# A change to a kernel

A Trainium2 kernel in raw Bass. Each change is traced through the code before it is run; then its result is given, and at the end why.

## The inputs

From the reference program:

~~~python
D_MODEL = 1024
BATCH = 1
SEQ = 256
DEPTH = 2
N_MIXERS = 2
N_META = 16
N_HEADS = 16
QK_NOPE_DIM = 64
QK_ROPE_DIM = 32
QK_HEAD_DIM = QK_NOPE_DIM + QK_ROPE_DIM
V_HEAD_DIM = 64
Q_LORA_RANK = 384
KV_LORA_RANK = 256
ROPE_THETA = 10000.0
Q_BLOCK = 128
POOL_WINDOWS = (2, 4, 8, 16)
N_POOL_GROUPS = len(POOL_WINDOWS)
POOL_GROUP_DIM = D_MODEL // N_POOL_GROUPS
D_FF = 2816
CONV_WIDTH = 3
NORM_EPS = 1e-6
N_MLA_LAYERS = len(range(0, DEPTH, N_MIXERS))
N_POOL_LAYERS = DEPTH - N_MLA_LAYERS
DEPTH_2 = 1
GLA_HEADS = 4
GLA_DK = 64
GLA_DV = 128
GLA_QK_DIM = GLA_HEADS * GLA_DK
GLA_V_DIM = GLA_HEADS * GLA_DV
GATE_RANK = 16
GATE_NORMALIZER = 16.0
CHUNK = 64
CONV_DIM = 512
IN_SPLITS = (GLA_QK_DIM, GLA_QK_DIM, GLA_V_DIM, GLA_V_DIM, GATE_RANK, CONV_DIM, CONV_DIM, CONV_DIM)
IN_DIM = sum(IN_SPLITS)
MIX_DIM = GLA_V_DIM + CONV_DIM
FFN_HIDDEN = int(math.ceil(8 * D_MODEL / 3 / 256) * 256)
PLE_DIM = 256
_drawn_inputs = setup_inputs
def setup_inputs(seed=0):
    out = dict(first_inputs(seed))
    for name, value in second_inputs(seed + 1).items():
        if name != "x":
            out[name + "_2"] = value
    return out
def setup_inputs(seed=0):
    import zlib
    import numpy as np
    out = dict(_drawn_inputs(seed))
    spreads = {}
    factors = {'ffn_conv_b': 4.541, 'b_gate_2': 7.221, 'gn_g_2': 7.096, 'ln2_g_2': 3.187, 'ln3_g_2': 8.0}
    for name, (base, spread) in spreads.items():
        noise = np.random.default_rng([zlib.crc32(name.encode()), seed]).standard_normal(out[name].shape)
        drawn = base * np.exp(spread * noise) if base else spread * noise
        out[name] = __import__('jax').numpy.asarray(drawn.astype(out[name].dtype))
    for name, factor in factors.items():
        out[name] = (out[name] * factor).astype(out[name].dtype)
    return out
~~~

## The kernel

This version passes the check below. Parts that the changes do not touch are left out, as marked.

~~~python
from contextlib import ExitStack
import numpy as np
import concourse.bass as bass
from concourse import mybir
F32 = mybir.dt.float32
F32R = mybir.dt.float32r
BF16 = mybir.dt.bfloat16
I32 = mybir.dt.int32
ALU = mybir.AluOpType
ACT = mybir.ActivationFunctionType
AX = mybir.AxisListType.X
BY_SQRT = ("a0", "cq", "ck", "a1", "post0", "f0", "fpost0", "post1", "fpost1", "out")
LOOPED = ("e", "fpost0", "fpost1")
P = 128
D = 1024
DC = D // P
META, SEQ = 16, 256
T1 = META + SEQ
HISTORY = 2
FF = 2816
FC = FF // P
NH, NOPE, ROPE, VD = 16, 64, 32, 64
# ... lines 23 to 32 left out
SCALE = float(NOPE + ROPE) ** -0.5
# ... lines 34 to 41 left out
SLOT = 24 * P
# ... lines 43 to 47 left out
NORM_BANK, R_BANK = 6, 7
# ... lines 49 to 51 left out
PIECES = DC // 2
# ... lines 53 to 88 left out
FIRST_UNIT, FIRST_BLOCK, UNITS, BLOCKS = {}, {}, [], []
# ... lines 90 to 108 left out
    first = n
# ... lines 110 to 127 left out
    def step(self, name=None):
        self.n += 1
        if name is not None:
            self.marks[name] = (self.engine, self.n, self.label if self.i is not None else None)
        return self.sem, 1
    def now(self):
        return self.sem, self.n if self.i is None else self.i * self.stride + self.n
def program(nc, dram, marks, final):
    ctx = ExitStack()
    with ctx:
# ... lines 138 to 142 left out
        def done(name, i=None):
            engine, n, loop = marks.get(name, ("scalar", 1, None))
            stride = marks.get(("stride", engine, loop), 1)
            if final and name not in marks:
                raise KeyError(name)
            if isinstance(i, tuple):
                i, n = i[0], n - i[1] * stride
            return step_sems[engine], n if i is None else i * stride + n
        products = sem("products")
        high_parts, low_parts_v, low_parts_g = sem("high_parts"), sem("low_parts_v"), sem("low_parts_g")
        freed = {"v": sem("freed_v"), "a": sem("freed_a")}
        loaded = [sem("weights_loaded_0"), sem("weights_loaded_1")]
        tables_in, ident_in = sem("tables_in"), sem("ident_in")
        h_in = [sem(f"h_in_{c}") for c in range(PIECES)]
        pieces_in = [sem(f"first_unit_in_{c}") for c in range(PIECES - 1)]
        gains_in = sem("first_gains_in")
# ... lines 159 to 163 left out
        raw = [sb(f"raw{s}", [P, SLOT]) for s in range(2)]
        wh = [sb(f"w_high{s}", [P, SLOT], F32R) for s in range(2)]
        wl = [sb(f"w_low{s}", [P, SLOT], F32R) for s in range(2)]
# ... lines 167 to 171 left out
        uh = sb("u_high", [P, DC, T1], F32R)
        ul = sb("u_low", [P, DC, T1], F32R)
        acc = sb("acc", [P, 1, 3 * P])
        sq = sb("sq", [P, 2, 3 * P])
# ... lines 176 to 189 left out
        Q = sb("q_heads", [P, NH, T1], stack=mla)
        K = sb("k_heads", [P, NH, T1], stack=mla)
# ... lines 192 to 231 left out
        bank = [ctx.enter_context(nc.psum_tensor(f"bank{b}", [P, 512], F32)) for b in range(8)]
        latent_sq = [sq[:, 0, 0:T1], sq[:, 1, 0:T1]] + [m[:, c, :] for c in (5, 6, 7)]
        def post1_square(c):
            return pool_sq[:, c, :]
        def first_blocks(t, k, n):
            x = t[:, 0:3 * 8 * P].rearrange("p (k c) -> p k c", k=k)
            return x[:, :, 0:n * P], x[:, :, n * P:8 * P]
        def whole(n):
            return p_raw
# ... lines 241 to 246 stand in the diff
            return UNITS[n]["first"] + UNITS[n]["blocks"]
        def first_pieces():
            w = UNITS[0]["tiles"] * P // PIECES
            return [slice(p * w, (p + 1) * w) for p in range(PIECES)]
        @block.sync
        def _(sp):
# ... lines 253 to 259 stand in the diff
                sp.wait_ge(high_parts, n - 1)
                sp.wait_ge(low_parts_v, n - 1)
                if shared:
                    sp.wait_ge(low_parts_g, n - 1)
            def q_rope_out(q4):
                sp.wait_ge(*done(f"q rope {q4}"))
                sp.wait_ge(freed["v"], BLOCKS[FIRST_BLOCK["uqr"] + q4]["freed"])
                for j in range(4):
                    for at, c in ((64, q4), (96, 4 + q4)):
                        sp.dma_start(Q[at:at + 32, 4 * q4 + j, :], m[32 * j:32 * j + 32, c, :])\
                            .then_inc(q_rope_in[q4], 16)
            for name, units, tiles, _, _ in STREAM:
                n0, cols, src = FIRST_UNIT[name], tiles * P, dram["w_" + name]
                if units < 8:
                    for u in range(units):
                        n = n0 + u
                        if n == 0:
                            continue
                        if n >= 2:
                            slot_free(n, pool_share(n - 2))
                        dst, from_ = raw[n % 2][:, 0:cols], src[u, :, :]
                        if name == "dkr":
                            dst = dst.rearrange("p (k c) -> p k c", c=P)
                            from_ = from_.rearrange("p (k c) -> p k c", c=2 * P)[:, :, 64:64 + P]
                        if name == "uqr":
                            dst = dst.rearrange("p (k c) -> p k c", c=P)
                            from_ = from_.rearrange("p (k s c) -> p k s c", s=2, c=P)[:, :, 0, :]
                        sp.dma_start(dst, from_).then_inc(loaded[n % 2], 16)
                        if name == "uv":
                            sp.wait_ge(*done("k rope full"))
                            sp.dma_start(K[64:P, :, :], kr[64:P, :].unsqueeze(1).to_broadcast([64, NH, T1]))\
                                .then_inc(k_rope_in, 16)
# ... lines 292 to 296 left out
                        if n == 1:
                            for dst, src_ in ((par[:, DC:NPAR], dram["par"][:, DC:NPAR]),
                                              (rope[:, :, :], dram["rope"]), (cmask[:, :], dram["cmask"])):
                                sp.dma_start(dst, src_).then_inc(tables_in, 16)
                else:
                    apart = 4 if not pool_share(n0 + 2) else 2 if not pool_share(n0 - 1) else 0
                    for u in range(apart):
                        slot_free(n0 + u, pool_share(n0 + u - 2))
                        sp.dma_start(raw[(n0 + u) % 2][:, 0:cols], src[u, :, :]).then_inc(loaded[(n0 + u) % 2], 16)
                    with sp.Fori(0, (units - apart) // 2) as i:
                        for k in range(apart, apart + 2):
                            n = 2 * i + (n0 + k)
                            slot_free(n, pool_share(n0 + k - 2))
                            sp.dma_start(raw[(n0 + k) % 2][:, 0:cols], src[2 * i + k, :, :])\
                                .then_inc(loaded[(n0 + k) % 2], 16)
                if name == "down0":
                    sp.wait_ge(*done("att out 7 low"))
                    sp.dma_start(wm[:, :, :], dram["window_means"]).then_inc(tables_in, 16)
                    sp.dma_start(p_raw, dram["w_pproj"][0, :, :]).then_inc(p_weights_in, 16)
                    sp.wait_ge(*done(f"x full 0 {FC}"))
                    sp.dma_start(cv[:, :, 0:SEQ], dram["p_t"]).then_inc(p_in, 16)
                if name == "down1":
                    sp.wait_ge(*done("post1 sums"))
                    sp.dma_start(lmask[:, :, :], dram["lmask"]).then_inc(tables_in, 16)
                    sp.dma_start(wgu[:, :], dram["wgu"]).then_inc(tables_in, 16)
            for c in range(0, DC, 2):
                sp.wait_ge(*done(f"final {c + 1}"))
                sp.dma_start(dram["out"][:, c:c + 2, :], m[:, c:c + 2, 0:SEQ]).then_inc(out_written, 16)
            sp.wait_ge(out_written, 16 * DC // 2)
# ... lines 326 to 340 left out
        def _(pe):
            S = Steps("tensor", step_sems["tensor"], marks)
            def parts_ready(n, i=None):
                at = n + 1 if i is None else 2 * i + (n + 1)
                pe.wait_ge(high_parts, at)
                pe.wait_ge(low_parts_v, at)
                if pool_share(n):
                    pe.wait_ge(low_parts_g, at)
# ... lines 349 to 359 left out
            def unit(n, T, xs, chunk_ready=None, middle=None, i=None, order=None, first_low=None, between={}):
                U = UNITS[n]
                nb, kc = U["blocks"], U["tiles"] // U["blocks"]
                if first_low is not None:
                    pe.wait_ge(*done(first_low))
                elif n > 0:
                    parts_ready(n, i)
                for b in range(nb):
                    bank_free(U["first"] + b, i, 2 * nb)
                for at, k in enumerate(order or range(kc)):
                    high_ready, low_ready = chunk_ready if isinstance(chunk_ready, tuple) else (chunk_ready, None)
                    if high_ready is not None:
                        high_ready(k)
                    if middle is not None and at == kc // 2:
                        middle()
                    if first_low is not None and k * nb * P == first_half(n):
                        parts_ready(n)
                    if at in between:
                        between[at]()
                    out = [bank[BLOCKS[U["first"] + b]["bank"]][:, 0:T] for b in range(nb)]
                    if low_ready is not None:
                        for b in range(nb):
                            hi, lo = weights(n, k * nb + b)
                            nc.tensor.matmul(out[b], hi, xs[0][:, k, 0:T], start=at == 0, stop=False)
                            nc.tensor.matmul(out[b], lo, xs[0][:, k, 0:T], start=False, stop=False)
                        low_ready(k)
                    for b in range(nb):
                        hi, lo = weights(n, k * nb + b)
                        if low_ready is not None:
                            last = nc.tensor.matmul(out[b], hi, xs[1][:, k, 0:T], start=False, stop=at == kc - 1)
                        else:
                            last = three(out[b], hi, lo, xs[0][:, k, 0:T], xs[1][:, k, 0:T], at == 0, at == kc - 1)
                        if at == kc - 1:
                            last.then_inc(products, 1)
            def whole_unit(n, T, h_ready):
                U = UNITS[n]
# ... lines 396 to 399 left out
                for k in range(kc):
                    h_ready(k)
                    for b in range(nb):
                        tile = slice((k * nb + b) * P, (k * nb + b + 1) * P)
                        last = nc.tensor.matmul(bank[BLOCKS[U["first"] + b]["bank"]][:, 0:T], whole(n)[:, tile], h[:, k, 0:T],
                                                start=k == 0, stop=k == kc - 1)
                        if k == kc - 1:
                            last.then_inc(products, 1)
# ... lines 408 to 412 left out
                    nc.tensor.matmul(bank[BLOCKS[b]["bank"]][:, 0:T1], whole(n)[:, 0:P], whole(n)[:, 0:T1], start=True, stop=True)
            def blocks_in_turn(n, T, operands, kc, first_low=None, first=0, middle=None, between={}):
                U = UNITS[n]
                if first_low is not None:
                    pe.wait_ge(*done(first_low))
                for b in range(U["blocks"]):
# ... lines 419 to 430 left out
                    last.then_inc(products, 1)
            def norm_sums(name, after, squares, last_chunk=False, over_what=None, late=(DC - 1,)):
                n, sums = len(squares), bank[NORM_BANK]
                what = over_what or [OVER_D] * n
                pe.wait_ge(*done(*after) if isinstance(after, tuple) else done(after))
                if over_what is not None:
                    nc.tensor.matmul(sums[:, 0:n], eps_w[:, :], ones[:, 0:n], start=True, stop=False,
                                     skip_group_check=True)
                for c, x in enumerate(squares):
                    last = nc.tensor.matmul(sums[0:x.shape[1], c:c + 1], x, over[:, what[c]:what[c] + 1],
                                            start=over_what is None and c == 0,
                                            stop=not last_chunk and c == n - 1, skip_group_check=True)
                for k in late if last_chunk else ():
                    if k == DC - 1:
                        last_sums(name, n)
                    else:
                        chunk_sums(name, n, k)
                if not last_chunk:
                    last.then_inc(*S.step(f"{name} sums"))
            def chunk_sums(name, n, k):
                pe.wait_ge(*done(f"{name} sq {k}"))
# ... lines 452 to 460 left out
            def norm_rows(name, outs, first=0, signal=None):
                pe.wait_ge(*done(f"{name} inverse"))
                w = norm_height(name)
                for c, out in enumerate(outs):
                    unit_rows = ident if name in BY_SQRT else row_ident
                    last = nc.tensor.matmul(out, ny[0:w, first + c:first + c + 1].to_broadcast([w, P]),
                                            unit_rows[0:w, 0:out.shape[1]], start=True, stop=True)
                last.then_inc(*S.step(signal or f"{name} rows"))
# ... lines 469 to 473 left out
                    nc.tensor.matmul(bank[BLOCKS[b]["bank"]][:, 0:T1], wh[n % 2][:, 0:P], wh[n % 2][:, 0:T1],
                                     start=True, stop=True)
# ... lines 476 to 482 left out
                    nc.tensor.matmul(bank[BLOCKS[b]["bank"]][:, 0:P], ones[:, :], ones[:, :], start=True, stop=True)
            def token_rows(b, n, at=0):
                return [bank[b][:, at + t0:at + t0 + w] for t0, w in token_tiles(n)]
            def latent_rows(b, at=0):
                return [bank[b][:, at + t0:at + t0 + n] for t0, n in TILES]
            def u_ready(name):
                def wait(c):
                    i, k = (c // 2, c % 2) if name == "e" and c < DC - 2 else (None, c)
                    pe.wait_ge(*done(f"{name} u high {k}", i))
                    pe.wait_ge(*done(f"{name} u low {k}", i))
                return wait
# ... lines 494 to 496 left out
            def squares(a, n):
                return [acc[:, a, t0:t0 + w] for t0, w in token_tiles(n)]
            def ffn_up(l, T, sums_name):
                n0 = FIRST_UNIT[f"up{l}"]
                us = (uh, ul)
                if l == 0:
                    whole_unit(n0, T, lambda k: pe.wait_ge(*done(f"f0 h {k}")))
                else:
                    unit(n0, T, us, high_then_low(sums_name))
                norm_sums(sums_name, f"{sums_name} acc {DC - 2}", squares(0, T), True)
                unit(n0 + 1, T, us, p_products_kept if l == 1 else u_ready("f0") if l == 0 else None, lambda: norm_rows(sums_name, token_rows(R_BANK, T)),
                     first_low=f"{sums_name} next low" if l < 2 else None)
                with pe.Fori(0, (FC - 2) // 2) as i:
                    for k in range(2):
                        unit(n0 + 2 + k, T, us, i=i)
            def ffn_down(l, T):
# ... lines 513 to 517 left out
                unit(n0, T, (xh, xl), x_ready)
                unit(n0 + 1, T, (xh, xl), first_low=f"first high {l} {FC - 1} low" if l < 2 else None)
                ahead = 2 if l < 2 else 0
                with pe.Fori(0, (DC - 2 - ahead) // 2) as i:
                    for k in range(2):
                        unit(n0 + 2 + k, T, (xh, xl), i=i)
                if l < 2:
                    name, n = f"fpost{l}", -(-T // P)
                    unit(n0 + DC - 2, T, (xh, xl))
                    unit(n0 + DC - 1, T, (xh, xl), None,
                         lambda: norm_sums(name, (f"{name} acc 1", (DC - 4) // 2), squares(0, T), True, late=(DC - 2,)))
                    keep_busy_early(n0 + DC)
                    last_sums(name, n)
                    keep_busy(n0 + DC, 4)
            pe.wait_ge(*done("ones"))
            for _ in range(16):
# ... lines 534 to 551 stand in the diff
                nc.tensor.matmul(sums[:, 0:3], eps_w[:, :], ones[:, 0:3], start=True, stop=False, skip_group_check=True)
                for i, (t0, nt_) in enumerate(TILES):
# ... lines 554 to 560 stand in the diff
                u_ready("c")(k)
            blocks_in_turn(FIRST_UNIT["uqn"], T1, lambda b, k: (lat_h[:, k, :], lat_l[:, k, :]), QC,
                           "uqn first low", 3, between={5: lambda: latent_sums("ck", QC, OVER_KV), 7: lambda: norm_rows("ck", latent_rows(NORM_BANK, P))})
            blocks_in_turn(FIRST_UNIT["uqr"], T1, lambda b, k: (lat_h[:, k, :], lat_l[:, k, :]), QC)
            for k in range(QC, QC + KC):
                u_ready("c")(k)
            blocks_in_turn(FIRST_UNIT["uk"], T1, lambda b, k: (lat_h[:, QC + k, :], lat_l[:, QC + k, :]), KC)
            def token_values(i):
                n = FIRST_UNIT["uv"]
                half, (q0, nq) = i // 3, QT[i % 3]
# ... lines 571 to 573 left out
                for k in range(KC):
                    at = slice(k * D + half * 512, k * D + half * 512 + 512)
                    toks = slice(q0, q0 + nq)
                    nc.tensor.matmul(out, lat_h[:, QC + k, toks], wh[n % 2][:, at], start=k == 0, stop=False)
                    nc.tensor.matmul(out, lat_h[:, QC + k, toks], wl[n % 2][:, at], start=False, stop=False)
                    last = nc.tensor.matmul(out, lat_l[:, QC + k, toks], wh[n % 2][:, at],
                                            start=False, stop=k == KC - 1)
                last.then_inc(products, 1)
            def head_scores(g):
# ... lines 583 to 587 left out
                for out, last_keys, (q0, nq) in ((X[0:96, 0:96], X[0:96, 0:96], QT[0]),
                                                 (X[0:96, 96:288], X[0:96, 192:288], QT[1]),
                                                 (Y[0:80, 0:T1], Y[0:80, 192:T1], QT[2])):
                    nc.tensor.matmul(out, Q[:, g, q0:q0 + nq], K[:, g, 0:q0 + nq], start=True, stop=False,
# ... lines 592 to 635 left out
            def out_chunks(chunks):
                n = FIRST_UNIT["wo"]
                for k in chunks:
# ... lines 639 to 642 left out
                    for b in range(2):
# ... lines 644 to 646 left out
                        if k == DC - 1:
                            last.then_inc(products, 1)
# ... lines 649 to 666 left out
            blocks_in_turn(n + 3, T1, lambda b, k: (uh[:, k, :], ul[:, k, :]), DC,
                           middle=lambda: norm_sums("post0", f"post0 acc {DC - 3}", squares(0, T1), True, late=(DC - 2,)))
# ... lines 669 to 726 left out
                    last = nc.tensor.matmul(bank[BLOCKS[b]["bank"]][:, t0:t0 + WIN_COLS[t]],
                                            pz[0:nt_, t, c * P:(c + 1) * P],
                                            wm[0:nt_, g, WIN_AT[t]:WIN_AT[t] + WIN_COLS[t]],
                                            start=t == 0, stop=t == len(QT) - 1, skip_group_check=True)
# ... lines 731 to 842 left out
            for u in range(4):
                unit(FIRST_UNIT["wout"] + u, T, (xh, xl), mix_ready if u == 0 else None,
                     first_low="second output unit low" if u == 1 else None)
# ... lines 846 to 852 left out
            blocks_in_turn(n + 3, T, lambda b, k: (uh[:, k, 0:T], ul[:, k, 0:T]), DC,
                           middle=lambda: norm_sums("out", f"out acc {DC - 5}", squares(0, T), True, late=()))
# ... lines 855 to 861 left out
        def _(act):
            S = Steps("scalar", step_sems["scalar"], marks)
            def high(n, i=None, first=None, middle=None):
                cols, U = UNITS[n]["tiles"] * P, UNITS[n]
                at = 16 * (n // 2 + 1)
                act.wait_ge(loaded[n % 2], at if i is None else 16 * i + at)
                if n >= 2:
                    at = through(n - 2)
                    act.wait_ge(products, at if i is None else i * 2 * UNITS[n - 2]["blocks"] + at)
                split = first_half(n) if first else 0
                if first:
                    nc.scalar.activation(wh[n % 2][:, 0:split], raw[n % 2][:, 0:split], ACT.Copy).then_inc(*S.step(first))
                if middle:
                    middle()
                nc.scalar.activation(wh[n % 2][:, split:cols], raw[n % 2][:, split:cols], ACT.Copy).then_inc(high_parts, 1)
            def whole_half(n, gain):
                act.wait_ge(loaded[n % 2], 16 * (n // 2 + 1))
                act.wait_ge(products, through(n - 2))
                width = UNITS[n]["blocks"] * P
                for k in range(DC // 2):
                    cs = slice(k * width, (k + 1) * width)
                    nc.scalar.activation(whole(n)[:, cs], raw[n % 2][:, cs], ACT.Copy, scale=pcol(gain, k))\
                        .then_inc(*((high_parts, 1) if k == DC // 2 - 1 else S.step()))
            def block_done(b, i=None, stride=0):
                act.wait_ge(products, b + 1 if i is None else i * stride + (b + 1))
            def square(name, c, src, T, sem_and_1, k=None, i=None):
                if name in SQUARES_IN_M:
                    nc.scalar.activation(m[:, c, 0:T], src, ACT.Square).then_inc(*sem_and_1)
                    return
                if i is not None and name != "e":
                    act.wait_ge(*done(f"{name} acc {k}", (i, 1)))
                elif i is not None:
                    pass
                elif c >= 2 and name in LOOPED:
                    act.wait_ge(*done(f"{name} acc {c % 2}", (DC - 4) // 2))
                elif c >= 2:
                    act.wait_ge(*done(f"{name} acc {c - 2}"))
                nc.scalar.activation(sq[:, (c if k is None else k) % 2, 0:T], src, ACT.Square).then_inc(*sem_and_1)
            def rms(name, n):
                act.wait_ge(*done(f"{name} sums"))
                w = norm_height(name)
                nc.scalar.activation(nt[0:w, 0:n], bank[NORM_BANK][0:w, 0:n], ACT.Sqrt).then_inc(*S.step(f"{name} rms"))
            def load_table(func):
                nc.scalar.activation(warm[:, :], ident[:, 0:1], func).then_inc(*S.step())
            def u_high(name, c, T, t0, gain, k=None, i=None):
                label = c if k is None else k
                if i is not None:
                    act.wait_ge(*done(f"{name} acc {k}", (i, 1)))
                nc.scalar.activation(uh[:, c, 0:T], h[:, c, t0:t0 + T], ACT.Copy, scale=pcol(gain, c))\
                    .then_inc(*S.step(f"{name} u high {label}"))
                square(name, c, h[:, c, t0:t0 + T], T, S.step(f"{name} sq {label}"), k, i)
            def post(name, c, n, b, gain, k=None, i=None, stride=0):
# ... lines 914 to 917 left out
                nc.scalar.activation(m[:, c, 0:T], src, ACT.Copy, scale=pcol(gain, c)).then_inc(freed["a"], 1)
            def ffn_up(l, T, conv, skip=0):
                n0, b0 = FIRST_UNIT[f"up{l}"], FIRST_BLOCK[f"up{l}"]
                def x_high(turn_, j):
                    k, i = turn_
                    act.wait_ge(*done(f"x full {l} {k}", i))
                    nc.scalar.activation(xh[:, j, 0:T], xf[:, 0:T], ACT.Copy).then_inc(*S.step(f"x high {l} {k}"))
                def turn(j, place, before):
                    k, i = place
                    n = n0 + (j if i is None else 2 + int(k[1]))
                    U = UNITS[n]
                    def conv_parts():
                        if before is not None:
                            act.wait_ge(*done(f"x full {l} {k}", i))
                        for hf in range(2):
                            B = BLOCKS[U["first"] + hf]
                            act.wait_ge(freed["v"], B["freed"] if i is None else 4 * i + B["freed"])
                            nc.scalar.activation(cv[:, hf, 0:T], ur[:, hf, 2 + skip:2 + skip + T], ACT.Identity,
                                                 bias=pcol(f"cb{l}", hf * FC + j),
                                                 scale=pcol(f"cw{l}", (2 * 2 + hf) * FC + j))\
# ... lines 938 to 944 left out
                    middle = (conv_parts if i is None and j == FC - 1 else None) if conv else None if k == 0 else lambda: silu(n, i, k)
                    high(n + 2, i, f"first high {l} {k}", middle=middle)
                    if conv and middle is None:
# ... lines 948 to 958 left out
            def ffn_down(l):
# ... lines 960 to 963 left out
                    for k in range(2):
                        post(f"fpost{l}", 2 * i + k, n0 + k, b0 + k, f"ffn_post{l}", k, i, 2)
                        high(n0 + k + 2, i)
                    S.leave((DC - 2) // 2)
                for c in range(DC - 2, DC):
                    post(f"fpost{l}", c, n0 + c, b0 + c, f"ffn_post{l}")
                    if c == DC - 1:
                        rms(f"fpost{l}", 3 if l == 0 else 2)
                    high(n0 + c + 2)
# ... lines 973 to 991 stand in the diff
            high(n + 2)
            def latent_squares(js):
                for j in js:
                    b = FIRST_BLOCK["dq"] + j
                    act.wait_ge(freed["v"], BLOCKS[b]["freed"])
                    nc.scalar.activation(latent_sq[j], m[:, j, :], ACT.Square).then_inc(*S.step(f"latent sq {j}"))
            def latents_high(js):
                for j in js:
                    act.wait_ge(*done(f"latent {j}"))
                    g = pcol("q_norm", j) if j < QC else pcol("kv_norm", j - QC)
                    nc.scalar.activation(lat_h[:, j, :], m[:, j, :], ACT.Copy, scale=g)\
                        .then_inc(*S.step(f"c u high {j}"))
            latent_squares(range(QC))
            rms("cq", 3)
            latents_high(range(QC))
            act.wait_ge(loaded[(n + 3) % 2], 16 * ((n + 3) // 2 + 1))
            act.wait_ge(products, through(n + 1))
            uqn_high, uqn_raw = (first_blocks(t[(n + 3) % 2], QC, 3) for t in (wh, raw))
            nc.scalar.activation(uqn_high[0], uqn_raw[0], ACT.Copy).then_inc(*S.step("uqn first high"))
            nc.scalar.activation(uqn_high[1], uqn_raw[1], ACT.Copy).then_inc(high_parts, 1)
            latent_squares(range(QC, QC + KC))
            high(n + 4)
            nc.scalar.activation(mask_b[:, :], cmask[:, :], ACT.Copy).then_inc(*S.step())
            nc.scalar.activation(ident_b[:, :], ident[0:96, 0:96], ACT.Copy).then_inc(*S.step("bf16 mask"))
            def heads_out(name, dst, blocks):
                for b in blocks:
                    block_done(FIRST_BLOCK[name] + b)
                    src = bank[BLOCKS[FIRST_BLOCK[name] + b]["bank"]]
                    nc.scalar.activation(dst[0:64, 2 * b, :], src[0:64, 0:T1], ACT.Copy).then_inc(*S.step())
                    nc.scalar.activation(dst[0:64, 2 * b + 1, :], src[64:128, 0:T1], ACT.Copy)\
                        .then_inc(freed["a"], 1)
            heads_out("uqn", Q, range(4))
            rms("ck", 3)
# ... lines 1025 to 1031 left out
            for s in range(NH + 4):
# ... lines 1033 to 1041 left out
                if s < NH:
                    act.wait_ge(*done(f"neg max {s}"))
                    X, Y = bank[s % 2], bank[2 + s % 2]
                    for t, src in enumerate((X[0:96, 0:96], X[0:96, 96:288], Y[0:80, 0:T1])):
                        nq, at, w = QT[t][1], (0, 96, 288)[t], src.shape[1]
                        step = S.step(f"exp {s}")
                        nc.scalar.activation(Pp[0:nq, s % 3, at:at + w], src, ACT.Exp, bias=nb[0:nq, s % 2, t:t + 1],
                                             scale=SCALE, accum_out=sm[0:nq, s % 3, t:t + 1]).then_inc(*step)
# ... lines 1050 to 1071 left out
            for c in range(DC):
                act.wait_ge(*done(f"a1 h {c}"))
                u_high("a1", c, T1, 0, "mix_pre1")
                if c in (4, 5):
                    if c == 4:
                        act.wait_ge(p_in, 16)
                    nc.scalar.activation(xh[:, 4 + c, 0:SEQ], cv[:, c - 4, 0:SEQ], ACT.Copy).then_inc(*S.step(f"p high {c - 4}"))
            act.wait_ge(p_weights_in, 16)
            for half in range(2):
                cs = slice(half * DC * P, (half + 1) * DC * P)
                nc.scalar.activation(p_wh[:, cs], p_raw[:, cs], ACT.Copy).then_inc(*S.step(f"p weights high {half}"))
            rms("a1", 3)
            act.wait_ge(*done("a1 1/rms"))
            for half, t in ((0, 0), (0, 2), (1, 1)):
                b, nt_ = FIRST_BLOCK["pool"] + half * len(QT) + t, QT[t][1]
                block_done(b)
                nc.scalar.activation(pz[0:nt_, t, half * 512:(half + 1) * 512], bank[BLOCKS[b]["bank"]][0:nt_, :],
                                     ACT.Copy, scale=nr[0:nt_, t:t + 1]).then_inc(freed["a"], 1)
            n = FIRST_UNIT["pool"]
            for c in range(DC):
                b = FIRST_BLOCK["pool"] + 2 * len(QT) + c
                block_done(b)
                nc.scalar.activation(post1_square(c), bank[BLOCKS[b]["bank"]][:, 0:T1], ACT.Square,
                                     scale=pcol("pool_scale", c)).then_inc(*S.step(f"post1 sq {c}"))
            rms("post1", 3)
            high(n + 2)
            def keep_p_products(i):
                act.wait_ge(*done(f"p block {i}"))
                nc.scalar.activation(flat(p_products[:, 2 * i:2 * i + 2, :]), bank[EMBEDDING_BANKS[i]][:, :], ACT.Copy)\
                    .then_inc(*S.step(f"p products {i}"))
# ... lines 1102 to 1120 left out
            def keep_gla_values(v):
                for t in range(2):
                    b = FIRST_BLOCK["gin_v"] + 2 * v + t
                    block_done(b)
                    act.wait_ge(*done("g 1/rms"))
# ... lines 1126 to 1224 left out
        def _(dve):
            S = Steps("vector", step_sems["vector"], marks)
            def low(n, i=None, first=None, middle=None):
                cols, split = vector_cols(n), 0
                if first:
                    split = first_half(n)
                    dve.wait_ge(*done(first, i))
                    nc.vector.tensor_tensor(wl[n % 2][:, 0:split], raw[n % 2][:, 0:split],
                                            wh[n % 2][:, 0:split].bitcast(F32), ALU.subtract)\
                        .then_inc(*S.step(f"{first} low"))
                if middle:
                    middle()
                dve.wait_ge(high_parts, n + 1 if i is None else 2 * i + (n + 1))
                nc.vector.tensor_tensor(wl[n % 2][:, split:cols], raw[n % 2][:, split:cols],
                                        wh[n % 2][:, split:cols].bitcast(F32), ALU.subtract).then_inc(low_parts_v, 1)
            def block_done(b, i=None, stride=0):
                dve.wait_ge(products, b + 1 if i is None else i * stride + (b + 1))
            def u_low(name, c, T, t0, gain, k=None, i=None):
                label = c if k is None else k
                dve.wait_ge(*done(f"{name} u high {label}", i))
                nc.vector.scalar_tensor_tensor(ul[:, c, 0:T], h[:, c, t0:t0 + T], pcol(gain, c),
                                               uh[:, c, 0:T].bitcast(F32), ALU.mult, ALU.subtract)\
                    .then_inc(*S.step(f"{name} u low {label}"))
            def norm(name, n):
                if name == "a1":
                    dve.wait_ge(*done("a1 rms"))
                    nc.vector.reciprocal(nr[:, 0:n], nt[:, 0:n]).then_inc(*S.step("a1 1/rms"))
                    return
                if name in BY_SQRT:
                    dve.wait_ge(*done(f"{name} rms"))
                    w = norm_height(name)
                    nc.vector.reciprocal(ny[0:w, 0:n], nt[0:w, 0:n]).then_inc(*S.step(f"{name} inverse"))
                    return
                dve.wait_ge(*done(f"{name} sums"))
                w = norm_height(name)
                x, t, y = bank[NORM_BANK][0:w, 0:n], nt[0:w, 0:n], ny[0:w, 0:n]
                nc.vector.tensor_scalar(t.bitcast(I32), x.bitcast(I32), 1, None, ALU.arith_shift_right)\
                    .then_inc(*S.step())
                dve.wait_ge(*S.now())
                nc.vector.tensor_scalar(y.bitcast(I32), t.bitcast(I32), -1.0, float(GUESS), ALU.mult, ALU.add)\
                    .then_inc(*S.step())
                dve.wait_ge(*S.now())
                nc.vector.tensor_tensor(t, y, y, ALU.mult).then_inc(*S.step())
                dve.wait_ge(*S.now())
                nc.vector.tensor_tensor(t, x, t, ALU.mult).then_inc(*S.step())
                dve.wait_ge(*S.now())
                nc.vector.scalar_tensor_tensor(y, t, -GUESS_B, y, ALU.add, ALU.mult).then_inc(*S.step())
                dve.wait_ge(*S.now())
                nc.vector.tensor_tensor(t, y, y, ALU.mult).then_inc(*S.step())
                dve.wait_ge(*S.now())
                nc.vector.scalar_tensor_tensor(t, x, GUESS_A * GUESS_A, t, ALU.mult, ALU.mult).then_inc(*S.step())
                dve.wait_ge(*S.now())
                nc.vector.scalar_tensor_tensor(t, t, -10.0 / 3.0, t, ALU.add, ALU.mult).then_inc(*S.step())
                dve.wait_ge(*S.now())
                nc.vector.scalar_tensor_tensor(y, t, 5.0, y, ALU.add, ALU.mult).then_inc(*S.step(f"{name} inverse"))
                if name == "g":
                    dve.wait_ge(*S.now())
                    nc.vector.tensor_scalar(nr[0:w, 0:n], y, FACTOR, None, ALU.mult).then_inc(*S.step(f"{name} 1/rms"))
            def tiles_of(T):
                return -(-T // P)
            def keep_rows(name, T):
                dve.wait_ge(*done(f"{name} rows"))
                nc.vector.tensor_copy(rows[:, 0:T], bank[R_BANK][:, 0:T]).then_inc(*S.step())
                dve.wait_ge(*S.now())
            def scaled(out, b, sem_and_1, T, i=None, stride=0):
                block_done(b, i, stride)
                nc.vector.tensor_tensor(out, bank[BLOCKS[b]["bank"]][:, 0:T], rows[:, 0:T], ALU.mult)\
# ... lines 1292 to 1294 left out
            def add_post(name, nxt, gain, T, t0, unit):
# ... lines 1296 to 1300 left out
                def scale(c):
# ... lines 1302 to 1315 left out
                half, cols, at = first_half(unit), vector_cols(unit), unit % 2
                dve.wait_ge(high_parts, unit + 1)
                def low_half(cs, signal):
                    nc.vector.tensor_tensor(wl[at][:, cs], raw[at][:, cs], wh[at][:, cs].bitcast(F32), ALU.subtract)\
                        .then_inc(*signal)
# ... lines 1321 to 1324 left out
            def ffn_up(l, T, conv, name, skip=0):
# ... lines 1326 to 1348 left out
                def turn(j, place, before):
# ... lines 1350 to 1356 left out
                    if conv:
# ... lines 1358 to 1361 left out
                        for tap in (1, 0):
                            for hf in range(2):
                                if tap == 1:
                                    dve.wait_ge(*done(f"tap 2 {l} {hf} {k}", i))
                                elif hf == 0:
                                    dve.wait_ge(*S.now())
                                nc.vector.scalar_tensor_tensor(
                                    cv[:, hf, 0:T], ur[:, hf, skip + tap:skip + tap + T], pcol(f"cw{l}", (tap * 2 + hf) * FC + j),
                                    cv[:, hf, 0:T], ALU.mult, ALU.add).then_inc(*S.step(f"taps {l} {hf} {k}"))
# ... lines 1371 to 1387 left out
                with dve.Fori(0, (DC - 2) // 2) as i:
                    for k in range(2):
                        low(n0 + k + 2, i)
                low(n0 + DC)
            nc.vector.memset(ones[:, :], 1.0).then_inc(*S.step("ones"))
            nc.vector.memset(eps_w[:, :], EPS / P).then_inc(*S.step())
            for i, n in enumerate(MEAN_OF):
                nc.vector.memset(over[:, i:i + 1], 1.0 / n).then_inc(*S.step())
            nc.vector.memset(ur[:, :, :], 0.0).then_inc(*S.step())
            nc.vector.memset(mx[:, :, :], 0.0).then_inc(*S.step())
# ... lines 1398 to 1421 stand in the diff
            def add_latent_squares(js):
                for j in js:
                    to = 0 if j < QC else QC
                    dve.wait_ge(*done(f"latent sq {j}"))
                    dve.wait_ge(*S.now())
                    nc.vector.tensor_tensor(latent_sq[to], latent_sq[to], latent_sq[j], ALU.add)\
                        .then_inc(*S.step(f"latent squares {to}"))
            def latents_out(js, rows_ready, r):
                dve.wait_ge(*done(rows_ready))
                for j in (*js, None):
                    if j is not None:
                        nc.vector.tensor_tensor(m[:, j, :], m[:, j, :], r, ALU.mult).then_inc(*S.step(f"latent {j}"))
                    if j != js[0]:
                        c = js[-1] if j is None else j - 1
                        dve.wait_ge(*done(f"c u high {c}"))
                        g = pcol("q_norm", c) if c < QC else pcol("kv_norm", c - QC)
                        nc.vector.scalar_tensor_tensor(lat_l[:, c, :], m[:, c, :], g, lat_h[:, c, :].bitcast(F32),
                                                       ALU.mult, ALU.subtract).then_inc(*S.step(f"c u low {c}"))
# ... lines 1440 to 1442 left out
            dve.wait_ge(ident_in, 16)
            nc.vector.tensor_scalar(row_ident[:, :], ident[:, :], FACTOR, None, ALU.mult).then_inc(*S.step())
            add_latent_squares((1, 2))
            nc.vector.tensor_tensor(psg[:, :], pcol("pool_scale", 0, 8), pcol("mix_post1", 0, 8), ALU.mult)\
                .then_inc(*S.step("pool gains"))
            for of, at in ((0, 0), (1, 32), (1, 64)):
                rows_of = slice(at, at + 32)
# ... lines 1450 to 1453 left out
            norm("cq", 3)
# ... lines 1455 to 1461 left out
            dve.wait_ge(high_parts, n + 1)
            nc.vector.tensor_tensor(uqn_low[1], uqn_raw[1], uqn_high[1].bitcast(F32), ALU.subtract)\
                .then_inc(low_parts_v, 1)
# ... lines 1465 to 1472 left out
            nc.vector.tensor_tensor(kr[64:P, :], kr[64:P, :], rb[64:P, :], ALU.add).then_inc(*S.step("k rope full"))
# ... lines 1474 to 1477 left out
            for q4 in range(4):
# ... lines 1479 to 1482 left out
                for hf, signal in ((0, S.step(f"q rope {q4}")), (1, (freed["v"], 1))):
                    nc.vector.tensor_tensor(m[:, 4 * hf + q4, :], bank[BLOCKS[b]["bank"]][:, 0:T1], rope[:, hf, :],
                                            ALU.mult).then_inc(*signal)
# ... lines 1486 to 1490 left out
                nc.vector.tensor_copy(V[0:nq, t, half * 512:(half + 1) * 512], bank[BLOCKS[b]["bank"]][0:nq, :])\
                    .then_inc(freed["v"], 1)
            def att_low(pair):
                dve.wait_ge(*done(f"att out {pair} high"))
                nc.vector.tensor_tensor(ul[:, pair, :], bank[6 + pair % 2][:, 0:T1], uh[:, pair, :].bitcast(F32),
                                        ALU.subtract).then_inc(*S.step(f"att out {pair} low"))
# ... lines 1497 to 1536 left out
            dve.wait_ge(high_parts, n + 1)
            by_chunk = lambda t: t[:, UNITS[n]["tiles"] * P // 2:UNITS[n]["tiles"] * P].rearrange("p (k c) -> p k c", k=DC // 2)
            nc.vector.tensor_tensor(by_chunk(whole(n)), by_chunk(raw[n % 2]),
                                    pcol("ffn_pre0", DC // 2, DC // 2).unsqueeze(2)
                                    .to_broadcast([P, DC // 2, UNITS[n]["blocks"] * P]), ALU.mult).then_inc(low_parts_v, 1)
# ... lines 1542 to 1550 left out
            def add_post0(c):
                dve.wait_ge(*done(f"post0 normed {c}"))
                nc.vector.tensor_tensor(h[:, c, :], h[:, c, :], normed[c % 3], ALU.add).then_inc(*S.step(f"f0 h {c}"))
# ... lines 1554 to 1561 left out
            half, cols, at = first_half(n + 1), vector_cols(n + 1), (n + 1) % 2
# ... lines 1563 to 1583 left out
                nc.vector.tensor_scalar(pz[0:nt_, t, half * 512:(half + 1) * 512], bank[BLOCKS[b]["bank"]][0:nt_, :],
                                        nr[0:nt_, t:t + 1], None, ALU.mult).then_inc(freed["v"], 1)
# ... lines 1586 to 1592 left out
                nc.vector.tensor_scalar(m[:, c, :], bank[BLOCKS[b]["bank"]][:, 0:T1], psg[:, c:c + 1], None, ALU.mult)\
# ... lines 1594 to 1607 left out
                nc.vector.scalar_tensor_tensor(gq[:, pair * T:(pair + 1) * T], bank[BLOCKS[b + 1 + pair]["bank"]][:, 0:T],
                                               float(GDK) ** -0.5, rows[:, 0:T], ALU.mult, ALU.mult)\
# ... lines 1610 to 1681 left out
            def conv_low(j, half):
                at, split, cols = (n + 6 + j) % 2, first_half(n + 6 + j), vector_cols(n + 6 + j)
                dve.wait_ge(high_parts, n + 7 + j)
                cs, signal = (slice(split, cols), (low_parts_v, 1)) if half else (slice(0, split), S.step(f"conv unit {j} low"))
# ... lines 1686 to 1745 left out
                nc.vector.tensor_tensor(h[:, c, META:T1], h[:, c, META:T1], bank[BLOCKS[b]["bank"]][:, 0:T], ALU.add)\
# ... lines 1747 to 1794 left out
            def low(n, i=None):
                if not pool_share(n):
                    return
                at = slice(vector_cols(n), UNITS[n]["tiles"] * P)
                pool.wait_ge(high_parts, n + 1 if i is None else 2 * i + (n + 1))
                nc.gpsimd.tensor_tensor(wl[n % 2][:, at], raw[n % 2][:, at], wh[n % 2][:, at].bitcast(F32),
                                        ALU.subtract).then_inc(low_parts_g, pool_counts(n))
# ... lines 1802 to 1906 left out
def _layout(x):
# ... lines 1908 to 1914 left out
    a["w_dq"] = _tiles(dqkv[:, 0:QR], 3)
# ... lines 1916 to 1922 left out
    cols = []
# ... lines 1924 to 1979 left out
def kernel(**inputs):
# ... lines 1981 to 1984 left out
    for final in (False, True):
        nc = bacc.Bacc("TRN2", target_bir_lowering=False, num_devices=1)
        dram = {name: nc.dram_tensor(f"{name}_dram", a.shape, mybir.dt.from_np(a.dtype), kind="ExternalInput").ap()
                for name, a in arrays.items()}
        dram["out"] = nc.dram_tensor("out_dram", (P, DC, SEQ), F32, kind="ExternalOutput").ap()
# ... lines 1990 to 1993 left out
~~~

## The check

Each version is built for the chip and then run in the instruction-level simulator with its race detector on. The run must end, and the outputs must be finite and agree with the reference within bounds. A version can fail by a data race, a semaphore race, a deadlock, NaN or inf, wrong values, a read of memory that it has not written, or a refusal by the build. The simulator fills memory that was never written with NaN and refuses most reads of bytes that still belong to an earlier tile. The race detector takes semaphore waits and drains, with what follows from them, as order. Queue order serves between TensorE's matmuls and transposes, except in the row-tile case below; on another engine it does not order a compute instruction's write after an earlier compute instruction's read, whatever the distance. It also counts as data races, when nothing orders them, two engines on one PSUM bank and 32-partition quadrant, reads included; two matmuls from different row tiles of one tiling mode into one bank and quadrant; and two Pool instructions in which different Q7 cores both read or both write the same 16 partitions, the cores being counted from each operand's start partition. A wait on an engine's compute instruction covers its earlier compute instructions. Most reads of SBUF or PSUM bytes last written under another tensor's name are refused, padding included.

## Change 1, to the kernel above

~~~diff
--- before.py
+++ after.py
@@ -241,6 +241,7 @@
         def pcol(name, j=0, n=1):
             return par[:, bass.ds(PCOLS[name] + j, n)]
         flat = lambda t: t.rearrange("p a t -> p (a t)")
+        first_weights, first_u = flat(K[:, :, :]), Q[:, 0:DC, :]
         p_raw, p_wh, p_wl = flat(p_products[:, :, :]), flat(xh[:, 10:18, :]), flat(xl[:, 10:18, :])
         block = ctx.enter_context(nc.Block())
         def through(n):
@@ -253,7 +254,7 @@
             sp.dma_start(par[:, 0:DC], dram["par"][:, 0:DC]).then_inc(gains_in, 16)
             for p, cols in enumerate(first_pieces()):
                 sp.dma_start(h[:, 2 * p:2 * p + 2, :], dram["h0"][:, 2 * p:2 * p + 2, :]).then_inc(h_in[p], 16)
-                sp.dma_start(raw[0][:, cols], dram["w_dq"][0, :, cols])\
+                sp.dma_start(first_weights[:, cols], dram["w_dq"][0, :, cols])\
                     .then_inc(loaded[0] if p == PIECES - 1 else pieces_in[p], 16)
             sp.dma_start(ident[:, :], dram["ident"]).then_inc(ident_in, 16)
             def slot_free(n, shared=True):
@@ -534,18 +535,24 @@
                 nc.tensor.matmul(bank[R_BANK][:, 0:P], ones[:, :], ones[:, :], start=True, stop=True)
             pe.wait_ge(*done("constants"))
             n = FIRST_UNIT["dq"]
-            def piece_ready(k):
-                p = k // 2
-                if p == PIECES - 1:
-                    parts_ready(0)
-                else:
-                    pe.wait_ge(*done(f"first high {p}"))
-                    pe.wait_ge(*done(f"first low {p}"))
-                u_ready("a0")(k)
-            unit(n, T1, (uh, ul), piece_ready,
-                 between={DC - 1: lambda: norm_sums("a0", f"a0 acc {DC - 2}", squares(0, T1), True)})
-            pe.wait_ge(ident_in, 16)
-            norm_rows("a0", token_rows(R_BANK, T1))
+            for k in range(DC):
+                if k == DC - 2:
+                    pe.wait_ge(loaded[0], 16)
+                    parts_ready(n)
+                    norm_sums("a0", f"a0 acc {DC - 2}", squares(0, T1), True)
+                elif k < DC - 2:
+                    if k % 2 == 0:
+                        pe.wait_ge(pieces_in[k // 2], 16)
+                    pe.wait_ge(*done(f"a0 u {k}"))
+                if k == DC - 1:
+                    pe.wait_ge(ident_in, 16)
+                    norm_rows("a0", token_rows(R_BANK, T1))
+                for b in range(3):
+                    tile = slice((3 * k + b) * P, (3 * k + b + 1) * P)
+                    last = nc.tensor.matmul(bank[BLOCKS[b]["bank"]][:, 0:T1], first_weights[:, tile], first_u[:, k, :],
+                                            start=k == 0, stop=k == DC - 1)
+                    if k == DC - 1:
+                        last.then_inc(products, 1)
             def latent_sums(name, j, what):
                 pe.wait_ge(*done(f"latent squares {j}"))
                 sums = bank[NORM_BANK]
@@ -554,7 +561,7 @@
                     last = nc.tensor.matmul(sums[0:nt_, i:i + 1], latent_sq[j][:, t0:t0 + nt_], over[:, what:what + 1],
                                             start=False, stop=True, skip_group_check=True)
                 last.then_inc(*S.step(f"{name} sums"))
-            unit(n + 1, T1, (uh, ul), first_low="second unit low",
+            unit(n + 1, T1, (uh, ul), u_ready("a0"), first_low="second unit low",
                  between={5: lambda: latent_sums("cq", 0, OVER_Q), 7: lambda: norm_rows("cq", latent_rows(R_BANK))})
             unit(n + 2, T1, (uh, ul))
             for k in range(QC):
@@ -973,19 +980,17 @@
             act.wait_ge(*done("ones"))
             nc.scalar.activation(warm[:, :], ones[:, 0:1], ACT.Sqrt).then_inc(*S.step())
             act.wait_ge(gains_in, 16)
-            for p, cols in enumerate(first_pieces()):
-                if p < PIECES - 1:
-                    act.wait_ge(pieces_in[p], 16)
-                    signal = S.step(f"first high {p}")
-                else:
-                    act.wait_ge(loaded[0], 16)
-                    signal = high_parts, 1
-                nc.scalar.activation(wh[0][:, cols], raw[0][:, cols], ACT.Copy).then_inc(*signal)
+            for p in range(PIECES):
+                c = 2 * p
                 act.wait_ge(h_in[p], 16)
-                for c in range(2 * p, 2 * p + 2):
-                    u_high("a0", c, T1, 0, "mix_pre0")
-            high(1, first="second unit")
-            rms("a0", 3)
+                nc.scalar.activation(first_u[:, c, :], h[:, c, :], ACT.Copy, scale=pcol("mix_pre0", c))\
+                    .then_inc(*(S.step(f"a0 u {c}") if p < PIECES - 1 else (high_parts, 1)))
+                for k in (c, c + 1):
+                    square("a0", k, h[:, k, :], T1, S.step(f"a0 sq {k}"))
+                for k in (c, c + 1):
+                    nc.scalar.activation(uh[:, k, :], h[:, k, :], ACT.Copy, scale=pcol("mix_pre0", k))\
+                        .then_inc(*S.step(f"a0 u high {k}"))
+            high(1, first="second unit", middle=lambda: rms("a0", 3))
             act.wait_ge(tables_in, 48)
             act.wait_ge(ident_in, 16)
             n = FIRST_UNIT["dq"]
@@ -1398,24 +1403,21 @@
             nc.vector.memset(sm[:, :, :], 1.0).then_inc(*S.step())
             nc.vector.memset(sq[:, :, :], 0.0).then_inc(*S.step())
             nc.vector.memset(acc[:, :, :], EPS_SHARE).then_inc(*S.step("constants"))
-            for p, cols in enumerate(first_pieces()):
-                if p < PIECES - 1:
-                    dve.wait_ge(*done(f"first high {p}"))
-                    signal = S.step(f"first low {p}")
-                else:
-                    dve.wait_ge(high_parts, 1)
-                    signal = low_parts_v, 1
-                nc.vector.tensor_tensor(wl[0][:, cols], raw[0][:, cols], wh[0][:, cols].bitcast(F32),
-                                        ALU.subtract).then_inc(*signal)
-                for c in range(2 * p, 2 * p + 2):
-                    u_low("a0", c, T1, 0, "mix_pre0")
-                for c in range(2 * p, min(2 * p + 2, DC - 1)):
-                    dve.wait_ge(*done(f"a0 sq {c}"))
+            dve.wait_ge(gains_in, 16)
+            for p in range(PIECES):
+                c = 2 * p + 1
+                dve.wait_ge(h_in[p], 16)
+                nc.vector.tensor_scalar(first_u[:, c, :], h[:, c, :], pcol("mix_pre0", c), None, ALU.mult)\
+                    .then_inc(*(S.step(f"a0 u {c}") if p < PIECES - 1 else (low_parts_v, 1)))
+                for k in range(c - 1, min(c + 1, DC - 1)):
+                    dve.wait_ge(*done(f"a0 sq {k}"))
                     dve.wait_ge(*S.now())
-                    nc.vector.tensor_tensor(acc[:, 0, 0:T1], acc[:, 0, 0:T1], m[:, c, :], ALU.add)\
-                        .then_inc(*S.step(f"a0 acc {c}"))
-            low(1, None, "second unit", lambda: norm("a0", tiles_of(T1)))
-            keep_rows("a0", T1)
+                    nc.vector.tensor_tensor(acc[:, 0, 0:T1], acc[:, 0, 0:T1], m[:, k, :], ALU.add)\
+                        .then_inc(*S.step(f"a0 acc {k}"))
+                for k in (c - 1, c):
+                    u_low("a0", k, T1, 0, "mix_pre0")
+            norm("a0", tiles_of(T1))
+            low(1, None, "second unit", lambda: keep_rows("a0", T1))
             def latents_in(js):
                 for j in js:
                     scaled(m[:, j, :], FIRST_BLOCK["dq"] + j, (freed["v"], 1), T1)
~~~

### Trace

1. The hunks, in order.
   - Names: `first_weights` is a flat view of `K`, and `first_u` is `Q[:, 0:DC, :]`.
   - SP: the four `w_dq` unit 0 pieces go to `first_weights` instead of `raw[0]`. They keep `pieces_in[0..2]` and `loaded[0]`.
   - PE, unit 0: one matmul per tile and chunk replaces `unit`. The norm sums sit at k = 6 and the rows at k = 7.
   - PE, unit 1: it gains `u_ready("a0")`.
   - ACT: it makes even chunks of `first_u`, squares and `uh`. The split of `raw[0]` and its waits on `pieces_in` and `loaded[0]` go. `rms` moves into `high(1)`.
   - DVE: it makes odd chunks of `first_u`, sums and `ul`. The low part of unit 0 goes. `norm` now comes before `low(1)`, and `keep_rows` moves inside it.

2. Sizes. `K` is [128, 16, 272], 4352 elements a row, and unit 0 uses 24·128 = 3072. Pieces are 768 columns wide: 0:768, 768:1536, 1536:2304, 2304:3072. Chunk pair 0/1 reads tiles 0..5, columns 0:768, which is piece 0. Pair 6/7 reads tiles 18..23, columns 2304:3072, which is piece 3. The tile index `3 * k + b` agrees with `k * nb + b` of `unit`. `Q[:, 0:8, :]` holds eight chunks of 272. No new memory is taken.

3. Operand types. Does fp32 suit these operands? Plain DMAs on SP move `m` into `Q` and `kr` into `K`, and the Trainium skill (DMA: Bandwidth & Descriptors) allows a cast only from GpSimd. `whole_unit` already multiplies plain weights by `h`. Each output is 272 fp32 columns in one bank. Nothing here is illegal.

4. Who writes the `first_u` chunks before PE reads them?
   - ACT writes c = 0, 2, 4 with `a0 u c` and c = 6 with `high_parts` 1.
   - DVE writes c = 1, 3, 5 with `a0 u c` and c = 7 with `low_parts_v` 1.
   - PE waits `a0 u k` for k < 6. At k = 6 it calls `parts_ready(0)`, which waits for both counts at 1.
   All eight are covered. The gain columns are covered by `gains_in` on both engines.

5. Can later writers of `Q` or `K` hit unit 0's reads? `heads_out("uqn", Q, ...)` waits on `products` of later blocks, so the first unit's matmuls are finished. The rope DMA into `K` waits for `k rope full`, a DVE step after the first unit's products. The Q rope DMA waits for `q rope` steps, later still. These are ordered.

6. Could the moved norm deadlock?
   - PE at k = 6 waits for `a0 acc 6`, and its late sum for `a0 sq 7`. ACT issues all squares before `high(1)`, and DVE's last trip makes acc 6 before its final `u_low`.
   - ACT in `high(1)` does the first half, then `rms` waits for PE's sums.
   - DVE's `norm` waits for `a0 rms`. PE at k = 7 waits for `a0 inverse` and then issues rows. DVE does the first low half, waits for the rows, then `high_parts` 2.
   Each wait points backward, with no cycle.

7. Unit 1 now reads `uh` and `ul` under `u_ready("a0")` for every chunk. High and low of chunk 7 are both waited on. Unit 2 comes after them on PE. This closes.

8. Which waits went with the removed ACT block? `act.wait_ge(loaded[0], 16)` came before the instruction that raised `high_parts` to 1. Now `high_parts` 1 comes from scaling `h` chunk 6, which waits only for `h_in[3]`. `low_parts_v` 1 comes from DVE's chunk 7, again after `h_in[3]`. The only wait for 16 on `loaded[0]` before the next load's issue is PE's, `pe.wait_ge(loaded[0], 16)`.

9. Who else raises `loaded[0]`? Unit 2: `sp.dma_start(dst, from_).then_inc(loaded[n % 2], 16)` with n = 2. It follows `slot_free(2, pool_share(0))`, which waits `high_parts` ≥ 1 and `low_parts_v` ≥ 1. If unit 0 counted as shared, `low_parts_g` ≥ 1 would come too, but the Pool helper gates on `high_parts` and never on `loaded[0]`. Before the change, `high_parts` 1 implied `loaded[0]` at 16. Now neither required count implies it, nor that PE passed its wait.

10. Does issue order on SP help? h piece 3 is issued, then weights piece 3, ident, unit 1, tables, unit 2. The Trainium skill (DMA: Bandwidth & Descriptors) says completion is not FIFO per issuing engine, and that two DMAs in flight sharing a semaphore let the later one's early increments fill the earlier one's count. `h_in[3]` does not cover weights piece 3. Sequence: h piece 3 lands, ACT and DVE scale chunks 6 and 7, SP issues unit 2 while weights piece 3 may still be moving. `loaded[0]` can then reach 16 as, say, 10 from piece 3 and 6 from unit 2. PE passes and reads columns 2304:3072 of `K` unlanded.

11. Does another path close it? PE's wait comes before its `products` increments, but SP's printed `slot_free` does not wait for `products`. `raw[0]` is no longer read by unit 0, so the destination itself is free. Lines 292 to 296 are left out; the printed SP lines hold no wait that covers `loaded[0]`. ACT's later `high(2)` waits for 32, the full total of both loads, so that one is sound. Units 1 and 3 are gated as before, because `high(1)` waits for `loaded[1]` at 16 before `high_parts` 2.

12. Remaining: `wh[0]` and `wl[0]` are first written by unit 2, with no printed read before it. Bank 7's rows and bank 6's sums are away from the output blocks. The forecast is therefore the shared `loaded[0]`: the wait for 16 can be met by increments of either of two unordered DMAs. The possible early read of `K` follows from that same wait, so the semaphore race should be reported first. A pass would need the detector to take SP queue order as completion order.

Verdict before the run: it fails with a semaphore race (chance of passing: 14 in 100).

### Result

The version failed with a semaphore race.

~~~text
SemaphoreRace: PE (I-520) waits for semaphore $110 weights_loaded_0 >= 16, which can be met by SP (I-60) (incremented it to 16) and also by SP (I-68) (incremented it to 32): on hardware the wait may pass after either.
~~~

## Trying a fix

Step 10 found it: PE I-520 waits `weights_loaded_0` >= 16; SP I-60 is weights piece 3, I-68 unit 2's load. SP must see 16 before issuing I-68; waiting there, rather than in ACT, leaves chunk scaling independent of the weights.

~~~diff
--- before.py
+++ after.py
@@ -279,4 +279,6 @@
                         if n >= 2:
                             slot_free(n, pool_share(n - 2))
+                        if n == 2:
+                            sp.wait_ge(loaded[0], 16)
                         dst, from_ = raw[n % 2][:, 0:cols], src[u, :, :]
                         if name == "dkr":
~~~

Unit 2's increments now follow the 16 that PE counts, so PE's wait is safe even if it passes late. Piece 3 needs nothing from SP after its issue, so the new wait cannot deadlock. `loaded[1]` keeps its guard through `high(1)`. No count or space changes. The remaining risk is a fault hidden behind this one, such as an ordering over `K` or `Q` resting on left-out lines. Chance of passing: 85 in 100.

The patched version passed the check.

The pass confirms that SP's wait for 16 on `loaded[0]` orders unit 2's load behind unit 0's last piece; the patched version was not run on a chip. It cures the fault and keeps the change whole. It gives up the overlap of those two loads into different buffers, and it holds SP's later issues too. Seeing 16 on SP is one way and not the only one: unit 2's load issued after PE's wait has passed, or a semaphore of its own for piece 3, would also keep the counts apart. The printed code shows no second place to mend: `high(1)` still waits for `loaded[1]` before `high_parts` 2.

## Why change 1 failed

Before the change, ACT's `act.wait_ge(loaded[0], 16)` came before the copy that raised `high_parts` to 1, and `slot_free` made SP wait for that count. The Trainium skill (DMA: Bandwidth & Descriptors) gives the rule: two DMAs in flight on one semaphore can fill each other's count. A chip could therefore let PE read columns 2304:3072 of `first_weights` before they land (not run).

The trace in hindsight. The verdict was right. Steps 8 to 10 decided it and hold: the removed ACT wait, the two counts now raised after `h_in[3]`, and unit 2's increment on the same semaphore. Step 11 rested partly on left-out lines 292 to 296, and step 9 left the Pool share of unit 0 open; the message settles that nothing there ordered the two loads. The pass of the patched version supports the closures of steps 4 to 7 in the simulator, since the patch touches none of the lines they rest on. The early read of `K` was named as a consequence of the same wait, and the new SP wait removes it.

To carry over. When a load's consumer moves to another engine or buffer, check whether the counts that gate the next DMA on the same semaphore still imply that the earlier load has landed, or that the wait for it has passed; issue order on SP supplies neither.
